# A change to a kernel

A Trainium2 kernel in Tile. Each change is traced through the code before it is run; then its result is given, and at the end why.

## The inputs

From the reference program:

~~~python
D_MODEL = 1024
BATCH = 1
SEQ = 512
DEPTH = 2
CHUNK = 64
Q_BLOCK = 128
RMS_EPS = 1e-6
ROPE_THETA = 500000.0
MLA_ROPE_THETA = 10000.0
MACARON_WEIGHT = 0.5
N_MOD = 9
D_FF = 2816
FOX_HEADS = 8
FOX_HD = 64
FOX_GATE_BIAS = 3.0
DSA_HEADS = 8
DSA_HD = 64
DSA_ROT = DSA_HD // 4
IDX_HEADS = 4
IDX_HD = 64
IDX_ROT = IDX_HD // 4
DSA_TOPK_MAX = 256
MLA_HEADS = 8
MLA_NOPE = 128
MLA_ROPE = 64
MLA_V = 128
MLA_Q_LORA = 384
MLA_KV_LORA = 256
MLA_DOWN = MLA_Q_LORA + MLA_KV_LORA + MLA_ROPE
HYB_SIZES = (FOX_HEADS * FOX_HD, FOX_HEADS * FOX_HD, FOX_HEADS * FOX_HD, FOX_HEADS,
             DSA_HEADS * DSA_HD, DSA_HEADS * DSA_HD, DSA_HEADS * DSA_HD,
             IDX_HEADS * IDX_HD, IDX_HEADS, IDX_HD)
HYB_IN = sum(HYB_SIZES)
HYB_OUT = FOX_HEADS * FOX_HD + DSA_HEADS * DSA_HD
N_EVEN = (DEPTH + 1) // 2
N_ODD = DEPTH // 2
D_FF_2 = 4 * D_MODEL
EPS = 1e-6
NEG_BIG = -1e30
M_HEADS = 4
M_DIM = D_MODEL // 16
M_WIDTH = M_HEADS * M_DIM
M_CONV = 4
M_CHUNK = 128
def setup_inputs(seed=0):
    out = dict(first_inputs(seed))
    for name, value in second_inputs(seed + 1).items():
        if name != "x":
            out[name + "_2"] = value
    return out
def setup_inputs(seed=0):
    import zlib
    import numpy as np
    out = dict(_drawn_inputs(seed))
    spreads = {}
    factors = {'norm_g': 5.083,
     'fox_b_f': 3.504,
     'mla_q_norm': 8.0,
     'mla_kv_norm': 8.0,
     'mlstm_norm_g_2': 8.0,
     'diff_q_norm_g_2': 7.515,
     'diff_k_norm_g_2': 7.57,
     'diff_subln_g_2': 4.37,
     'hgrn_lb_param_2': 3.283,
     'hgrn_norm_g_2': 8.0}
    for name, (base, spread) in spreads.items():
        noise = np.random.default_rng([zlib.crc32(name.encode()), seed]).standard_normal(out[name].shape)
        drawn = base * np.exp(spread * noise) if base else spread * noise
        out[name] = __import__('jax').numpy.asarray(drawn.astype(out[name].dtype))
    for name, factor in factors.items():
        out[name] = (out[name] * factor).astype(out[name].dtype)
    return out
~~~

## The kernel

This version passes the check below. Parts that the changes do not touch are left out, as marked.

~~~python
import math
from collections import deque
from contextlib import ExitStack
import numpy as np
import concourse.bass as bass
import concourse.tile as tile
from concourse import mybir
from concourse._compat import with_exitstack
F32 = mybir.dt.float32
F32R = mybir.dt.float32r
BF16 = mybir.dt.bfloat16
I32 = mybir.dt.int32
# ... lines 13 to 16 left out
PSUM = bass.MemoryType.PSUM
P = 128
S = 512
D = 1024
KD = D // P
NT = S // P
HALF = S // 2
FF = 2816
FF2 = 4096
EPS = 1e-6
# ... lines 27 to 89 left out
        for hi, lo, k0, kn, n in self.parts:
# ... lines 91 to 95 left out
        for hi, lo, k0, kn, n in self.parts:
# ... lines 97 to 101 left out
class Kern:
    def __init__(self, ctx, tc, A, out, upto=None):
        self.tc, self.nc, self.A, self.out, self.upto = tc, tc.nc, A, out, upto
        self.ctx = ctx
# ... lines 106 to 111 left out
        self.ps = pool("ps", space=PSUM)
        self.uid = 0
        self.pend = deque()
# ... lines 115 to 122 left out
    def nm(self, s="t"):
        self.uid += 1
        return f"{s}_{self.uid}"
    def pa(self, tag="a"):
        return self.ps.tile([P, 512], F32, tag=tag, name=self.nm("ps" + tag), bufs={"a": 5, "t": 2, "o": 1}[tag])
    def up_tile(self, tag, shape=(P, KD, S), dt=F32R):
        return self.up.tile(list(shape), dt, tag=tag, name=self.nm(tag))
    def ct(self, shape, dt=F32, name=None):
        return self.cp.tile(shape, dt, name=self.nm(name or "c"), tag=self.nm(name or "ct"))
    def act(self, out, in_, func, **k):
        i = None
        want = TABLE.get(func)
        if want is not None and want != self.table:
            i = self.nc.scalar.preload_act_table_set(want).ins
            for n in self.users:
                self.after(i, n)
            self.table, self.users, self.loader = want, [], i.name
        a = self.nc.scalar.activation(out, in_, func, **k)
        if want is not None:
            self.after(a.ins, self.loader)
            self.users.append(a.ins.name)
        return a
# ... lines 145 to 147 left out
    def add_w(self, key, src, kn, n, pieces=None, gap=False):
        per = max(1, PART // n)
# ... lines 150 to 168 left out
        self.plan.append(dict(kind="w", key=key, k0=0, kn=2 * len(blocks), n=n, src=[
            (2 * b, 2, 0, a.rearrange("(k p) n -> p k n", p=P)) for b, a in enumerate(blocks)]))
# ... lines 171 to 218 left out
    def get(self, key):
        ids = self.keys[key]
        while self.next_split <= ids[-1]:
            assert self._can_split(), (key, self.slots_used)
            self._split()
        w = Weights(0, 0)
        for i in ids:
            e = self.plan[i]
            w.parts.append((e["hi"], e["lo"], e["k0"], e["kn"], e["n"]))
        return w
    def rel(self, key):
        self.slots_used -= len(self.keys[key])
# ... lines 231 to 236 left out
    def flush(self):
        while self.pend:
            self.pend.popleft()()
    def mm(self, out, l, r, start, stop):
        self.nc.tensor.matmul(out, l, r, start=start, stop=stop)
# ... lines 242 to 245 left out
    def tr(self, out, in_):
        p = in_.shape[0]
        self.nc.tensor.transpose(out, in_, self.ident[:p, :p])
    def c(self, name):
        o, n = COLS[name]
        return self.cst[:, o:o + n]
    def ada_done(self, i, j, g, acc, row=False):
# ... lines 253 to 286 left out
        src = self.hT[:, j, half * HALF:(half + 1) * HALF]
# ... lines 288 to 308 left out
    def rstd(self, ps, dim, x, r, t, eps=EPS, dve=False):
        nc = self.nc
        if dve:
            nc.vector.tensor_scalar(x, ps, 1.0 / dim, eps, op0=ALU.mult, op1=ALU.add)
        b = dict(bias=self.eps) if eps else {}
        self.act(r, ps, AF.Ln, scale=1.0 / dim, **b)
        self.act(r, r, AF.Exp, scale=-0.5)
        self.act(t, r, AF.Square)
        if not dve:
            self.act(x, ps, AF.Identity, scale=1.0 / dim, **b)
        nc.vector.tensor_tensor(x, x, t, op=ALU.mult)
        nc.vector.scalar_tensor_tensor(r, x, -3.0, r, op0=ALU.add, op1=ALU.mult)
        return r
    def norm_fin(self, N, half, js=range(KD)):
        with self.tc.high_priority():
            self.norm_fin_(N, half, js)
    def norm_fin_(self, N, half, js):
        nc = self.nc
        assert N["n"][half] == KD
        sl = slice(half * HALF, (half + 1) * HALF)
# ... lines 329 to 349 left out
        for j in js:
            a = N["A"][:, j:j + 1]
            src = self.hT[:, j, sl]
# ... lines 353 to 362 left out
        if N["F"] is not None:
            r1 = nt("rstd")
            self.rstd(ps[:, :HALF], D, nt("nv"), r1, nt("nv"))
            for j in range(KD):
                src = self.hT[:, j, sl]
                nc.vector.scalar_tensor_tensor(src, src, N["F"][:, j:j + 1], r1, op0=ALU.mult, op1=ALU.mult)
    def u(self, k, t0=0, t1=S):
# ... lines 370 to 376 left out
    def proj(self, ps, w, c0, M, t0=0, t1=S, ks=range(KD)):
        for k in ks:
            self.mm3(ps[:M, t0:t1], w.at(k, c0, c0 + M), self.u(k, t0, t1), k == 0, k == KD - 1)
    def proj_tok(self, ps, w, n, t):
        for k in range(KD):
            self.mm3(ps[:, :n], self.u(k, t * P, (t + 1) * P), w.at(k, 0, n), k == 0, k == KD - 1)
    def out_group(self, key, nk, act, G, last, N):
        def run(w, c, dc, t0, t1):
            ps = self.pa("a" if (2 * c + dc) % 3 == 2 else "t")
            for k in range(nk):
                hi, lo = act(k)
                self.mm3(ps[:, t0:t1], w.at(k, dc * P, (dc + 1) * P), (hi[:, t0:t1], lo[:, t0:t1]),
                         k == 0, k == nk - 1)
            j = c * 2 + dc
            self.resid(ps[:, t0:t1], j, t0, t1, G)
            if last and N is not None:
                for half in range(2):
                    if t0 <= half * HALF and (half + 1) * HALF <= t1:
                        self.norm_sq(N, j, half)
            self.tick()
        if not last:
            for c in range(4):
                w = self.get(key + (c,))
                for dc in range(2):
                    yield lambda w=w, c=c, dc=dc: run(w, c, dc, 0, S)
                yield lambda c=c: self.rel(key + (c,))
# ... lines 403 to 410 left out
        for half in range(2):
# ... lines 412 to 420 left out
    def plan_ffn(self, i, jj, ada=()):
        A = self.A
        ada = [(a, k) for a in ada for k in range(KD)]
        st = dict(key=0, done=0)
        def mix():
# ... lines 426 to 430 left out
        for n in range(FF // 256):
# ... lines 432 to 436 left out
            if g is not None:
                f0, G = g * 8, (8, 8, 6)[g]
# ... lines 439 to 444 left out
        for k0 in (0, 4):
# ... lines 446 to 450 left out
    def run_ffn(self, i, jj, N, first=None):
        nc, tc = self.nc, self.tc
        with tc.tile_pool(name=self.nm("ffn"), bufs=1) as ph:
# ... lines 454 to 493 left out
            for n in range(FF // 256):
                unit(n)
                g = {4: 0, 8: 1, 10: 2}.get(n)
                if g is not None:
                    G = self.modv(i, 2 + 6 * jj)
# ... lines 499 to 502 left out
    def plan_mlp(self, l):
        A = self.A
# ... lines 505 to 510 left out
    def run_mlp(self, l, N):
        nc, tc = self.nc, self.tc
        with tc.tile_pool(name=self.nm("mlp"), bufs=1) as ph:
# ... lines 514 to 542 left out
            for n in range(FF2 // 256):
                unit(n)
                g = {4: 0, 8: 1, 12: 2, 15: 3}.get(n)
                if g is not None:
                    last = g == 3
# ... lines 548 to 551 left out
    def rope_tables(self, ph, pos, inv):
# ... lines 553 to 562 left out
        for bits in (8, 8, 8, None):
# ... lines 564 to 569 left out
            nc.vector.scalar_tensor_tensor(ang, n, -cst, ang, op0=ALU.mult, op1=ALU.add)
        lim = 3.1415925
        nc.vector.tensor_scalar(ang, ang, lim, -lim, op0=ALU.min, op1=ALU.max)
        self.act(Sn, ang, AF.Sin)
# ... lines 574 to 587 stand in the diff
        j = 0
        for i, f in enumerate(main):
            f()
            want = (i + 1) * m // n if n else m
            while j < want:
                side[j]()
                self.tick()
                j += 1
        while j < m:
            side[j]()
            self.tick()
            j += 1
    def transposes(self, e, PT, i):
        pt = self.pa("t")
# ... lines 602 to 608 left out
    def head_steps(self, T, soft, v, outrows, after, pb=2, getpt=None):
        st = {}
# ... lines 611 to 620 left out
    def pipeline(self, heads):
        out, prev = [], None
        for s, t, v in heads:
            if prev is None:
                out += [s[0], s[1], s[2], t[0], s[3], t[1]]
            else:
                pt, pv = prev
                out += [s[0], pt[2], s[1], pt[3], pv, s[2], t[0], s[3], t[1]]
            prev = (t, v)
        t, v = prev
        out += [t[2], t[3], v]
        return out
    def softmax(self, T, src, n, scale=1.0):
        nc = self.nc
        m = T("mx", 4, F32, (P, 1))
        nc.vector.tensor_reduce(m, src, op=ALU.max, axis=AX.X, negate=True)
# ... lines 637 to 642 left out
    def split_ps(self, T, ps, tag, bufs, out=None):
        hi, lo = out or (T(tag + "h", bufs, F32R), T(tag + "l", bufs, F32R))
        self.act(hi, ps, AF.Copy)
        self.nc.vector.tensor_tensor(lo, ps, hi.bitcast(F32), op=ALU.subtract)
        return hi, lo
    def plan_hybrid(self):
# ... lines 649 to 659 left out
        wo = self.A["hyb_w_out"][0]
# ... lines 661 to 673 left out
        for half in range(2):
# ... lines 675 to 679 left out
    def tok_groups(self, key, n, dst, c0):
        def g(t):
            if t == 0:
                self._wt = self.get(key)
            ps = self.pa("a")
            self.proj_tok(ps, self._wt, n, t)
            self.act(dst[:, t, c0:c0 + n], ps[:, :n], AF.Copy)
            if t == NT - 1:
                self.rel(key)
            self.tick()
        return [lambda t=t: g(t) for t in range(NT)]
    def chunk_group(self, key, fn):
        def g():
            w = self.get(key)
            ps = self.pa("a")
            self.proj(ps, w, 0, P)
            fn(ps)
            self.rel(key)
            self.tick()
        return g
    def run_hybrid(self, N):
        nc, tc = self.nc, self.tc
        assert not self.bg
        G = self.modv(0, 5)
        with tc.tile_pool(name="hyb", bufs=1) as ph:
# ... lines 705 to 709 left out
            iqs = [T("q", 2), T("k", 2)]
# ... lines 711 to 724 left out
            pt = self.pa("t")
            for t in range(NT):
                self.tr(pt[:, t * P:t * P + 76], sms[:76, t * P:(t + 1) * P])
            iw = T("iw", 1, F32, (P, NT, 4))
            nc.vector.tensor_scalar(iw, pt.rearrange("p (a b) -> p a b", b=P)[:, :, 72:76], 0.5, None, op0=ALU.mult)
            iqT = [T("L", 2), T("L", 2)]
            ikT = T("ik")
            ik2 = T("rs2")
            self.act(ik2[:64], sms[:64], AF.Copy)
# ... lines 734 to 742 stand in the diff
            def score(i, h):
                n = (i + 1) * P
                ps = self.pa("a")
                b = 64 * (h % 2)
                self.mm(ps[:, :n], iqT[h // 2][b:b + 64, i * P:(i + 1) * P], ikT[b:b + 64, :n], True, True)
                r = T("e", 4)
                self.act(r[:, :n], ps[:, :n], AF.Relu, scale=0.125)
# ... lines 750 to 763 left out
            qk = {}
            def fq(p):
                def f(ps):
                    qk["q", p] = T("q", 2)
                    self.act(qk["q", p], ps, AF.Copy, scale=0.125)
                return self.chunk_group(("fq", p), f)
            def fk(p):
                def f(ps):
                    qk["k", p] = T("k", 2)
                    self.act(qk["k", p], ps, AF.Copy)
# ... lines 774 to 780 left out
            mix = {}
            po = {}
# ... lines 783 to 795 left out
            def dsa_soft(h):
                def soft(i):
# ... lines 798 to 801 left out
                    if i == 0:
                        self.mm(ps[:, :n], self.identb, self.chunkb, False, True)
                        src = ps[:, :n]
                    else:
                        L = T("L", 2)
                        nc.vector.tensor_tensor(L[:, :n], ps[:, :n], M[:, i, :n], op=ALU.add)
                        src = L[:, :n]
# ... lines 809 to 812 left out
            def heads(p, soft, v, base):
                res = []
                for hh in range(2):
                    h = 2 * p + hh
                    def rows(hh=hh):
                        if hh == 0:
                            po["o"] = self.pa("o")
                        return po["o"][64 * hh:64 * hh + 64]
                    def after(hh=hh):
                        if hh == 1:
                            mix[base + p] = self.split_ps(T, po["o"], "mix", 6)
# ... lines 824 to 842 stand in the diff
                if p < 3:
                    main = [fq(p + 1), fk(p + 1)]
                    self.weave(main, heads(p, fox_soft, fv, 0))
                else:
                    side = heads(p, fox_soft, fv, 0)
                    k = len(side) // 2
                    for f in side[:k]:
# ... lines 850 to 854 left out
                    self.weave(self.tok_groups(("dv", 0), 256, dvt["v"], 0)
                               + self.tok_groups(("dv", 1), 256, dvt["v"], 256)
                               + [dq(0), dk(0)] + rope_steps(0), side[k:])
            dv = dvt["v"]
            N = N()
            for p in range(4):
                main = []
# ... lines 862 to 882 stand in the diff
        w, r = T("ra")[:n], T("rb")[:n]
        self.act(t, x, AF.Abs)
        self.act(t, t, AF.Exp, scale=-1.0)
        nc.vector.tensor_scalar(w, t, 1.0, None, op0=ALU.add)
        self.act(dst, w, AF.Ln)
        self.act(r, dst, AF.Exp, scale=-1.0)
        nc.vector.scalar_tensor_tensor(t, w, -1.0, t, op0=ALU.add, op1=ALU.subtract)
        nc.vector.tensor_tensor(t, t, r, op=ALU.mult)
        nc.vector.tensor_tensor(dst, dst, t, op=ALU.subtract)
        self.act(t, x, AF.Relu, scale=-1.0)
        nc.vector.tensor_tensor(dst, dst, t, op=ALU.add)
    def plan_mla(self):
        A = self.A
        wd, uq, ukv, wo = A["mla_w_down"][0], A["mla_w_uq"][0], A["mla_w_ukv"][0], A["mla_w_out"][0]
# ... lines 897 to 909 left out
    def run_mla(self, N):
        nc, tc = self.nc, self.tc
        G = self.modv(1, 5)
        with tc.tile_pool(name="mla", bufs=1) as ph:
# ... lines 914 to 921 left out
            def take(j, ps):
# ... lines 923 to 926 left out
                else:
                    sq = T("e", 4)
                    self.act(sq, ps, AF.Square)
                    nc.vector.tensor_tensor(acc, acc, sq, op=ALU.add)
            def apply(js, acc, dim, g):
# ... lines 932 to 938 stand in the diff
                    self.act(ch[:, j, :], v, AF.Copy)
                    nc.vector.tensor_tensor(cl[:, j, :], v, ch[:, j, :].bitcast(F32), op=ALU.subtract)
            for j in range(4):
                take(j, pss[j])
            w2 = self.get(("md", 2))
# ... lines 944 to 950 left out
            krs = T("rs")
            self.act(krs[:64], ps[:64], AF.Copy)
# ... lines 953 to 961 stand in the diff
            hd = {}
            g1 = self.up_tile("uh", (P, 2, 4, S))
            pts = self.up_tile("ul", (P, 2, NT, S), F32)
            def gq(h):
                def f():
                    w = self.get(("uq", h // 2))
                    ps = self.pa("a")
                    sub(ps, w, ((h % 2) * P, (h % 2) * P + P), 3, 0)
                    hd["qn", h] = T("qn", 4)
                    self.act(hd["qn", h], ps, AF.Copy)
                    self.tick()
                return f
            def gqr(p):
                def f():
                    w = self.get(("uq", p))
                    ps = self.pa("a")
                    sub(ps, w, (256, 384), 3, 0)
# ... lines 979 to 984 stand in the diff
            def gk(h):
                def f():
                    w = self.get(("ukv", h // 2))
                    ps = self.pa("a")
                    sub(ps, w, ((h % 2) * 256, (h % 2) * 256 + P), 2, 3)
                    hd["kn", h] = T("kn", 4)
                    nc.vector.tensor_copy(hd["kn", h], ps)
                    self.tick()
                return f
            def gv(p, t):
                def f():
                    w = self.get(("ukv", p))
                    if t == 0:
                        hd["v", p] = T("v", 2, F32, (P, NT, 256))
                    ps = self.pa("a")
                    for k in range(2):
                        self.mm3(ps[:, :256].rearrange("p (a b) -> p a b", b=P),
                                 (ch[:, 3 + k, t * P:(t + 1) * P], cl[:, 3 + k, t * P:(t + 1) * P]),
                                 w.at3(k, P, 256, 2, P), k == 0, k == 1)
                    self.act(hd["v", p][:, t, :], ps[:, :256], AF.Copy)
                    if t == NT - 1:
                        self.rel(("ukv", p))
                    self.tick()
# ... lines 1008 to 1014 stand in the diff
                def f(i):
                    n = (i + 1) * P
                    b = 64 * (h % 2)
                    ps = self.pa("a")
                    self.mm(ps[:, :n], hd["qn", h][:, i * P:n], hd["kn", h][:, :n], True, False)
                    self.mm(ps[:, i * P:n], self.identb, self.chunkb, False, False)
                    self.mm(ps[:, :n], hd["qr", h // 2][b:b + 64, i * P:n], kr[b:b + 64, :n], False, True)
                    e, rc = self.softmax(T, ps[:, :n], n, sc)
                    nc.vector.tensor_scalar(e[:, :n], e[:, :n], rc, None, op0=ALU.mult)
                    return e
                return f
            def heads(p):
                res = []
                for hh in range(2):
                    h = 2 * p + hh
                    def rows():
                        po["o"] = self.pa("o")
                        return po["o"]
                    def after(h=h):
# ... lines 1034 to 1047 stand in the diff
    def plan_mix2(self, l):
        w = self.A["w_in_2"][l]
        cols = lambda a, n: w[:, a:a + n]
        for key, a in (("hq", 2568), ("mq", 0), ("mk", 256), ("hf", 2824)):
            self.add_w((key, l), cols(a, 256), KD, 256)
        self.add_w(("mg", l), None, KD, 36, pieces=[(0, cols(1028, 4)), (32, cols(1024, 4))], gap=True)
        self.add_w(("hi", l), cols(3080, 256), KD, 256)
# ... lines 1055 to 1069 stand in the diff
            cc = slice(c * 256, (c + 1) * 256)
            self.add_rows(("wo2", l, 0, c), 256, [wo[0:256, cc], wo[768:1024, cc]])
        for c in range(4):
            self.add_w(("wo2", l, 1, c), wo[256:768, c * 256:(c + 1) * 256], 4, 256)
    def normblk(self, T, ps, mat, dim, gain, dst):
        nc = self.nc
        sq = T("nq", 2)
        self.act(sq, ps, AF.Square)
        def two():
            p2 = self.pa("t")
            self.mm(p2, self.c(mat), sq, True, True)
            self.rstd(p2, dim, T("ra"), sq, T("rb"))
            nc.vector.scalar_tensor_tensor(dst, ps, gain, sq, op0=ALU.mult, op1=ALU.mult)
        return two
    def split_sb(self, T, y, tags):
        hi, lo = (T(t, 4 if t == "hx" else 1, F32R) for t in tags)
        self.act(hi, y, AF.Copy)
        self.nc.vector.tensor_tensor(lo, y, hi.bitcast(F32), op=ALU.subtract)
        return hi, lo
# ... lines 1089 to 1092 left out
        self.act(t, t, AF.Exp, scale=-1.0)
        self.act(t, t, AF.Ln, bias=1.0)
        self.act(dst, ps, AF.Relu, scale=-1.0)
        nc.vector.tensor_tensor(t, t, dst, op=ALU.add)
        self.act(dst, t, AF.Exp, scale=-1.0)
        if times_x:
            nc.vector.tensor_tensor(dst, dst, ps, op=ALU.mult)
    def run_mix2(self, l, N):
        nc, tc = self.nc, self.tc
        with tc.tile_pool(name=f"mx{l}", bufs=1) as ph:
# ... lines 1103 to 1168 left out
            fx, sp, ig, t0 = T("e", 4)[:4], T("e", 4)[:4], T("e", 4)[:4], T("e", 4)[:4]
# ... lines 1170 to 1172 left out
            nF, g, Mr = fx, ig, t0
# ... lines 1174 to 1177 left out
            gs = T("gh", 1, F32R)
            gf = gs.bitcast(F32)
            nc.gpsimd.memset(gf, 0.0)
            self.act(gs[0:4], g, AF.Copy)
            nc.vector.tensor_tensor(gs[32:36], g, gf[0:4], op=ALU.subtract)
            hv, mv = T("hv", 1, F32, (P, NT, 256)), T("mv", 1, F32, (P, NT, 256))
# ... lines 1184 to 1196 stand in the diff
                    gate[x, c] = T("gate")
                    self.sigmoid(T, ps, gate[x, c], silu)
                return self.chunk_group((x, l, c), f)
            def hgrn(c):
# ... lines 1201 to 1244 left out
                def diag(t):
                    return t[:, 0:512].rearrange("p (t c) -> p t c", c=P)
                def tiles(a, b, sl):
                    ps = self.pa("a")
                    for t in range(NT):
                        self.mm(ps[:, t * P:(t + 1) * P], a[sl, t * P:(t + 1) * P], b[sl, t * P:(t + 1) * P], True, True)
                    return ps.rearrange("p (t c) -> p t c", c=P)
                def start_head(hh):
                    sl = slice(64 * hh, 64 * hh + 64)
                    AT = st["AT", hh] = T("PT", 2, F32, (P, NT * S))
# ... lines 1255 to 1269 left out
                def level(m):
                    d = T("hx", 4)
                    v = lambda t: t.rearrange("p (b m) -> p b m", m=2 * m)
                    B3 = v(B)
                    nc.vector.tensor_tensor(v(d), B3, B3[:, :, m - 1:m].to_broadcast([P, S // (2 * m), 2 * m]), op=ALU.subtract)
                    self.act(d, d, AF.Abs)
                    self.act(d, d, AF.Exp, scale=-1.0)
# ... lines 1277 to 1286 stand in the diff
                        self.mm(out[:, j * P:(j + 1) * P], v(j), AT[:, j * P:(j + 1) * P], j == 0, j == NT - 1)
                        if j < NT - 1:
                            w = (NT - 1 - j) * P
                            self.mm(out[:, (j + 1) * P:], v(j), AT[:, o:o + w], False, False)
                            o += w
                def pv(hh):
# ... lines 1293 to 1295 left out
                    if hh == 1:
                        st["y"] = T("nh")
                        st["n"] = self.normblk(T, po["o"], "blk", 64, self.hng[:, l:l + 1], st["y"])
                def fin():
                    st["n"]()
                    nc.vector.tensor_tensor(st["y"], st["y"], gate["hg", c], op=ALU.mult)
# ... lines 1302 to 1308 stand in the diff
                    b = 64 * (h % 2)
                    n = (i + 1) * P
                    wdt = max(n, 256)
                    pg = self.pa("a")
                    self.mm(pg[:, :wdt], self.sel8[:, h:h + 1].to_broadcast([P, P]), gs[:, :wdt], True, False)
                    self.mm(pg[:, i * P:n], self.identb, self.causal, False, True)
# ... lines 1315 to 1326 left out
            def mlstm(p):
                res, st = [], {}
                for hh in range(2):
                    h = 2 * p + hh
                    def rows(hh=hh):
                        if hh == 0:
                            po["o"] = self.pa("o")
                        return po["o"][64 * hh:64 * hh + 64]
                    def after(hh=hh):
# ... lines 1336 to 1362 stand in the diff
                    es = []
                    for c in range(2):
                        b = 64 * c
                        ps = self.pa("a")
                        self.mm(ps[:, :n], qk["aq", h][b:b + 64, i * P:n], qk["ak", h][b:b + 64, :n], True, False)
                        self.mm(ps[:, i * P:n], self.identb, self.causal, False, True)
# ... lines 1369 to 1375 left out
            av = {}
            def diff(hs):
                res = []
                for h in hs:
                    def rows():
                        po["o"] = self.pa("o")
# ... lines 1382 to 1402 stand in the diff
        nc, tc, A = self.nc, self.tc, self.A
        dma = nc.sync.dma_start
        self.cst = self.ct([P, KEEP], name="cst")
        self.lv = {m: self.ct([P, P], U8, name="lv") for m in LEVELS}
# ... lines 1407 to 1410 left out
        self.hT = self.ct([P, KD, S], name="hT")
        self.mods = self.ct([P, 18, KD], name="mods")
        self.ropeC, self.ropeS = self.ct([P, S], name="rC"), self.ct([P, S], name="rS")
# ... lines 1414 to 1421 left out
        self.lp = tc.tile_pool(name="late", bufs=1)
        ph = self.lp.__enter__()
        sp = tc.tile_pool(name="start", bufs=1)
# ... lines 1425 to 1428 left out
        st = [ph.tile([P, P], F32, name=f"st{i}", tag=f"st{i}") for i in range(4)]
# ... lines 1430 to 1458 left out
        self.sg, self.qg, self.kg = VB[:, 113:115], VB[:, 115:117], VB[:, 117:119]
        self.mng, self.hng = VB[:, 119:121], VB[:, 121:123]
        self.conv = VC
        def rows_t(s_, V, a, b):
            pt = self.pa("t")
# ... lines 1464 to 1469 left out
        for t_ in range(NT):
            for g in range(2):
                pt = self.pa("a")
# ... lines 1473 to 1476 left out
        for half in range(2):
# ... lines 1478 to 1494 left out
        for js in ((), range(4)):
# ... lines 1496 to 1503 left out
        T = {}
# ... lines 1505 to 1580 left out
    def rope_again(self, pos, inv):
        nc, tc = self.nc, self.tc
        with tc.tile_pool(name=self.nm("rp"), bufs=1) as ph:
            p = ph.tile([P, S], F32, name=self.nm("pos"))
            if pos:
                i = ph.tile([P, S], I32, name=self.nm("posi"))
                nc.scalar.dma_start(i, self.A["positions"].to_broadcast([P, S]))
                nc.vector.tensor_copy(p, i)
            else:
                nc.gpsimd.iota(p, pattern=[[1, S]], base=0, channel_multiplier=0, allow_small_or_imprecise_dtypes=True)
            self.rope_tables(ph, p, self.c(inv))
    def store(self):
        nc, tc = self.nc, self.tc
        with tc.tile_pool(name="st", bufs=1) as ph:
            for half in range(2):
                for g in range(2):
                    for t in (2 * half, 2 * half + 1):
                        o = ph.tile([P, 512], F32, tag="o", name=self.nm("o"), bufs=8)
                        pt = self.pa("a")
                        for k in range(4):
                            self.tr(pt[:, k * P:(k + 1) * P], self.hT[:, g * 4 + k, t * P:(t + 1) * P])
                        (nc.vector.tensor_copy if t % 2 else lambda a, b: self.act(a, b, AF.Copy))(o, pt)
                        nc.sync.dma_start(self.out[0, t * P:(t + 1) * P, g * 512:(g + 1) * 512], o)
    def run(self):
        steps = self.upto
        stages = ["ffn00", "hyb", "ffn01", "ffn10", "mla", "ffn11", "mix0", "mlp0", "mix1", "mlp1"]
        n = len(stages) if steps is None else steps
        on = lambda s: stages.index(s) < n
        self.plan_ffn(0, 0, [(0, 2), (0, 4), (0, 3), (0, 5), (0, 7), (0, 6), (0, 8)])
        if on("hyb"):
# ... lines 1611 to 1644 left out
            if on("mix0"):
                pass
        for l in range(2):
            if on(f"mix{l}"):
                self.run_mix2(l, nxt(f"mlp{l}", lambda l=l: self.norm_begin(self.n2[l])))
            if on(f"mlp{l}"):
                self.run_mlp(l, nxt("mix1", lambda: self.norm_begin(self.n1[1])) if l == 0 else (lambda: None))
        self.flush()
        self.store()
INS = ['x', 'c', 'positions', 'ada_w', 'ada_b', 'norm_g', 'ffn_w_gate', 'ffn_w_up', 'ffn_w_down', 'hyb_w_in',
       'fox_b_f', 'hyb_w_out', 'mla_w_down', 'mla_q_norm', 'mla_kv_norm', 'mla_w_uq', 'mla_w_ukv', 'mla_w_out',
       'final_g', 'norm1_g_2', 'w_in_2', 'mlstm_conv_w_2', 'mlstm_gate_b_2', 'mlstm_norm_g_2', 'diff_q_norm_g_2',
       'diff_k_norm_g_2', 'diff_lambda_2', 'diff_subln_g_2', 'hgrn_lb_param_2', 'hgrn_norm_g_2', 'w_out_2',
       'norm2_g_2', 'w_up_2', 'w_down_2']
@with_exitstack
def tile_block(ctx: ExitStack, tc, A, out, upto=None):
    Kern(ctx, tc, A, out, upto).run()
def kernel(**inputs):
# ... lines 1663 to 1666 left out
    for name in INS:
        a = np.ascontiguousarray(inputs[name])
        arrays[f"in_{name}_dram"] = a
        A[name] = nc.dram_tensor(f"in_{name}_dram", a.shape, mybir.dt.from_np(a.dtype), kind="ExternalInput").ap()
    arrays["in_const_dram"] = CONST
    A["const"] = nc.dram_tensor("in_const_dram", CONST.shape, F32, kind="ExternalInput").ap()
# ... lines 1673 to 1677 left out
~~~

## The check

Each version is built for the chip and then run in the instruction-level simulator with its race detector on. The run must end, and the outputs must be finite and agree with the reference within bounds. A version can fail by a data race, a semaphore race, a deadlock, NaN or inf, wrong values, a read of memory that it has not written, or a refusal by the build. The simulator fills memory that was never written with NaN and refuses most reads of bytes that still belong to an earlier tile. Tile gives a tile its slot at its first write; tiles of one tag take their slots in the order in which the code first writes them, while other ready work may be reordered; a deadlock over slots is found when the kernel is built.

## Change 1, to the kernel above

~~~diff
--- before.py
+++ after.py
@@ -574,14 +574,15 @@
         self.act(n, ang, AF.Sin, scale=0.5)
         self.act(n, n, AF.Square)
         nc.vector.tensor_scalar(C, n, -2.0, 1.0, op0=ALU.mult, op1=ALU.add)
-    def rope(self, T, src, dst, rot):
+    def rope(self, src, dst, rot):
         nc = self.nc
-        ps = self.pa("a")
-        a, b = T("ra"), T("rb")
-        nc.vector.tensor_tensor(b, src, self.ropeS, op=ALU.mult)
-        self.mm(ps, self.c(rot), b, True, True)
-        nc.gpsimd.tensor_tensor(a, src, self.ropeC, op=ALU.mult)
-        nc.vector.tensor_tensor(dst, ps, a, op=ALU.add)
+        nc.vector.tensor_tensor(dst, src, self.ropeS, op=ALU.mult)
+        nc.gpsimd.tensor_tensor(src, src, self.ropeC, op=ALU.mult)
+        def two():
+            ps = self.pa("a")
+            self.mm(ps, self.c(rot), dst, True, True)
+            nc.vector.tensor_tensor(dst, ps, src, op=ALU.add)
+        return two
     def weave(self, main, side):
         main, side = list(main), list(side)
         n, m = len(main), len(side)
@@ -734,9 +735,10 @@
             self.act(ik2[64:], sms[:64], AF.Copy)
             fv = T("fv", 1, F32, (P, NT, 512))
             main = self.tok_groups(("fv", 0), 256, fv, 0)
-            self.weave(main, [lambda: self.rope(T, iqs[0], iqT[0], "rot8"),
-                              lambda: self.rope(T, iqs[1], iqT[1], "rot8"),
-                              lambda: self.rope(T, ik2, ikT, "rot8")])
+            rot = []
+            ro = lambda src, dst: lambda: rot.append(self.rope(src, dst, "rot8"))
+            fin = lambda: rot.pop(0)()
+            self.weave(main, [ro(iqs[0], iqT[0]), ro(iqs[1], iqT[1]), fin, ro(ik2, ikT), fin, fin])
             sc = T("dv", 1, F32, (P, NT, S))
             M = T("M", 1, BF16, (P, NT, S))
             mx8 = T("mx8", 1, F32, (P, 8))
@@ -824,19 +826,20 @@
                     res.append(self.head_steps(T, soft(h), lambda j, h=h: v[:, j, h * 64:(h + 1) * 64], rows, after, 1))
                 return self.pipeline(res)
             def rope_steps(p):
-                return [lambda: self.rope(T, qk["dqs", p], qk["dq", p], "rot8"),
-                        lambda: self.rope(T, qk["dks", p], qk["dk", p], "rot8")]
+                return [lambda: qk["dqr", p](), lambda: qk["dkr", p]()]
             def dq(p):
                 def f(ps):
                     qk["dqs", p] = T("rs", 1)
                     self.act(qk["dqs", p], ps, AF.Copy, scale=0.125)
                     qk["dq", p] = T("q", 2)
+                    qk["dqr", p] = self.rope(qk["dqs", p], qk["dq", p], "rot8")
                 return self.chunk_group(("dq", p), f)
             def dk(p):
                 def f(ps):
                     qk["dks", p] = T("rs2", 1)
                     self.act(qk["dks", p], ps, AF.Copy)
                     qk["dk", p] = T("k", 2)
+                    qk["dkr", p] = self.rope(qk["dks", p], qk["dk", p], "rot8")
                 return self.chunk_group(("dk", p), f)
             dvt = {}
             for p in range(4):
@@ -862,21 +865,24 @@
                 if p < 3:
                     main += [dq(p + 1), dk(p + 1)] + rope_steps(p + 1)
                 if p < 2:
-                    main += [lambda c=c: self.wo_tile(("wo", 0, 0), c, lambda k: mix[k], G) for c in (2 * p, 2 * p + 1)]
+                    for c in (2 * p, 2 * p + 1):
+                        main += self.wo_tile(("wo", 0, 0), c, lambda k: mix[k], G)
                 self.weave(main,
                            heads(p, dsa_soft, dv, 4))
             for f in self.out_group(("wo", 0, 1), 4, lambda k: mix[4 + k], G, True, N):
                 f()
     def wo_tile(self, key, c, act, G):
-        w = self.get(key + (c,))
-        for dc in range(2):
+        def run(dc):
+            w = self.get(key + (c,))
             ps = self.pa("t")
             for k in range(4):
                 hi, lo = act(k)
                 self.mm3(ps, w.at(k, dc * P, (dc + 1) * P), (hi, lo), k == 0, k == 3)
             self.resid(ps, c * 2 + dc, 0, S, G)
             self.tick()
-        self.rel(key + (c,))
+            if dc == 1:
+                self.rel(key + (c,))
+        return [lambda: run(0), lambda: run(1)]
     def softplus_neg(self, T, x, t, dst):
         nc = self.nc
         n = x.shape[0]
@@ -932,7 +938,7 @@
                 ps = self.pa("o")
                 self.mm(ps, self.c("ones"), acc, True, True)
                 r = T("rb")
-                self.rstd(ps, dim, T("ra"), r, T("kr"))
+                self.rstd(ps, dim, T("ra"), r, T("e", 4))
                 for j in js:
                     v = T("e", 4)
                     nc.vector.scalar_tensor_tensor(v, cs[j], g[:, j - js[0]:j - js[0] + 1], r, op0=ALU.mult, op1=ALU.mult)
@@ -953,9 +959,9 @@
             self.act(krs[64:], ps[:64], AF.Copy)
             self.rel(("md", 2))
             self.tick()
+            kr = T("kr")
+            krr = self.rope(krs, kr, "rot32")
             apply([3, 4], acck, 256, self.kvg)
-            kr = T("kr")
-            self.rope(T, krs, kr, "rot32")
             def sub(ps, w, cols, ks, j0):
                 for k in range(ks):
                     self.mm3(ps, w.at(k, *cols), (ch[:, j0 + k, :], cl[:, j0 + k, :]), k == 0, k == ks - 1)
@@ -979,6 +985,7 @@
                     hd["qrs", p] = T("rs")
                     self.act(hd["qrs", p], ps, AF.Copy)
                     hd["qr", p] = T("qr", 2)
+                    hd["r", p] = self.rope(hd["qrs", p], hd["qr", p], "rot32")
                     self.rel(("uq", p))
                     self.tick()
                 return f
@@ -1008,7 +1015,7 @@
                 return f
             def groups(p):
                 return ([gq(2 * p), gq(2 * p + 1), gqr(p), gk(2 * p), gk(2 * p + 1),
-                         lambda: self.rope(T, hd["qrs", p], hd["qr", p], "rot32")] + [gv(p, t) for t in range(NT)])
+                         lambda: hd["r", p]()] + [gv(p, t) for t in range(NT)])
             mix, po = {}, {}
             sc = 192.0 ** -0.5
             def soft(h):
@@ -1034,14 +1041,15 @@
                         mix[h] = self.split_ps(T, po["o"], "mix", 4, (g1[:, 0, h], g1[:, 1, h]) if h < 4 else None)
                     res.append(self.head_steps(T, soft(h), lambda j, hh=hh, p=p: hd["v", p][:, j, hh * P:(hh + 1) * P], rows, after, getpt=lambda hh=hh: pts[:, hh]))
                 return self.pipeline(res)
-            for f in groups(0):
+            gs = groups(0)
+            for f in gs[:3] + [krr] + gs[3:]:
                 f()
             N = N()
             for p in range(4):
                 if p < 3:
                     main = groups(p + 1)
                 else:
-                    main = [lambda c=c: self.wo_tile(("wo", 1, 0), c, lambda k: mix[k], G) for c in range(4)]
+                    main = [f for c in range(4) for f in self.wo_tile(("wo", 1, 0), c, lambda k: mix[k], G)]
                 self.weave(main, heads(p))
             for f in self.out_group(("wo", 1, 1), 4, lambda k: mix[4 + k], G, True, N):
                 f()
@@ -1055,15 +1063,15 @@
         qk = lambda h: [self.add_w((x, l, h), cols(a + h * P, P), KD, P) for x, a in (("aq", 1032), ("ak", 1544))]
         one = lambda x, a, c: self.add_w((x, l, c), cols(a + c * P, P), KD, P)
         self.add_w(("mv", l), cols(512, 256), KD, 256)
+        qk(0)
         one("hg", 3336, 0)
-        qk(0)
+        qk(1)
         one("hg", 3336, 1)
-        qk(1)
         one("mo", 768, 0)
         self.add_w(("av", l, 0), cols(2056, 256), KD, 256)
         one("mo", 768, 1)
+        qk(2)
         self.add_w(("av", l, 1), cols(2312, 256), KD, 256)
-        qk(2)
         qk(3)
         wo = self.A["w_out_2"][l]
         for c in range(4):
@@ -1184,13 +1192,6 @@
             for f in self.tok_groups(("hi", l), 256, hv, 0):
                 f()
             mcol = T("mcol", 1, F32, (P, NT, 8))
-            pt = self.pa("t")
-            for t in range(NT):
-                for i, r in enumerate((Mr, sp)):
-                    self.tr(pt[:, t * 8 + 4 * i:t * 8 + 4 * i + 4], r[:, t * P:(t + 1) * P])
-            ptv = pt[:, :32].rearrange("p (a b) -> p a b", b=8)
-            nc.vector.tensor_scalar(mcol[:, :, 0:4], ptv[:, :, 0:4], -1.0, None, op0=ALU.mult)
-            self.act(mcol[:, :, 4:8], ptv[:, :, 4:8], AF.Exp, scale=-1.0)
             mix, po, gate = {}, {}, {}
             def ggate(x, c, silu):
                 def f(ps):
@@ -1277,10 +1278,18 @@
                     z = st["Z"] = T("hx", 4)
                     for x, h in ((k, slice(0, m)), (q, slice(m, 2 * m))):
                         nc.vector.tensor_tensor(v(z)[:, :, h], v(x)[:, :, h], v(d)[:, :, h], op=ALU.mult)
-                def lvmm(m, hh):
-                    z = st["Z"]
-                    ps = tiles(z, z, slice(64 * hh, 64 * hh + 64))
-                    nc.vector.copy_predicated(diag(st["AT", hh]), self.lv[m][:, None, :].to_broadcast([P, NT, P]), ps)
+                def lvmm(m):
+                    z, ps = st["Z"], self.pa("a")
+                    sec = lambda x: x.rearrange("p (b m) -> p b m", m=2 * m)[:, :, m:]
+                    for t in range(NT):
+                        for hh in range(2):
+                            zt = z[64 * hh:64 * hh + 64, t * P:(t + 1) * P]
+                            o = hh * 256 + t * 64
+                            self.mm(ps[:, o:o + 64].rearrange("p (b m) -> p b m", m=m), zt, sec(zt), True, True)
+                    mask = sec(self.lv[m])[:, None].to_broadcast([P, NT, 64 // m, m])
+                    for hh in range(2):
+                        at = st["AT", hh][:, 0:512].rearrange("p (t b m) -> p t b m", t=NT, m=2 * m)[:, :, :, m:]
+                        nc.vector.copy_predicated(at, mask, ps[:, hh * 256:hh * 256 + 256].rearrange("p (t b m) -> p t b m", t=NT, m=m))
                 def pvs(out, v, AT):
                     o = 512
                     for j in range(NT):
@@ -1302,7 +1311,7 @@
                     mix[2 + c] = self.split_sb(T, st["y"], (f"hq{c}", f"hk{c}"))
                 steps = [base, big, lambda: start_head(0), lambda: start_head(1)]
                 for m in LEVELS:
-                    steps += [lambda m=m: level(m), lambda m=m: lvmm(m, 0), lambda m=m: lvmm(m, 1)]
+                    steps += [lambda m=m: level(m), lambda m=m: lvmm(m)]
                 return steps + [lambda: pv(0), lambda: pv(1), fin]
             def ml_soft(h):
                 def soft(i):
@@ -1336,27 +1345,31 @@
                         if hh == 1:
                             st["y"] = T("nh")
                             st["n"] = self.normblk(T, po["o"], "blk", 64, self.mng[:, l:l + 1], st["y"])
+                            self.pend += [lambda: None, fin]
                     res.append(self.head_steps(T, ml_soft(h), lambda j, h=h: mv[:, j, h * 64:(h + 1) * 64], rows, after))
                 def fin():
                     st["n"]()
                     nc.vector.tensor_tensor(st["y"], st["y"], gate["mo", p], op=ALU.mult)
                     mix[p] = self.split_sb(T, st["y"], (f"mqk{p}", f"mqk{2 + p}"))
-                return self.pipeline(res) + [fin]
+                return res
             qk = {}
             def aqk(x, h):
                 st = {}
                 def f(ps):
                     st["y"] = T("as", 2)
                     st["n"] = self.normblk(T, ps, "blk", 64, (self.qg if x == "aq" else self.kg)[:, l:l + 1], st["y"])
+                def r():
+                    qk[x, h] = T(x, 2)
+                    st["r"] = self.rope(st["y"], qk[x, h], "rot8")
                 def g():
                     st["n"]()
-                def r():
-                    qk[x, h] = T(x, 2)
-                    self.rope(T, st["y"], qk[x, h], "rot8")
-                return self.chunk_group((x, l, h), f), g, r
-            def aqks(h):
+                    if h < 2:
+                        r()
+                return self.chunk_group((x, l, h), f), g, lambda: st["r"](), r
+            def aqks(h, *mid):
+                mid = list(mid)
                 q, k = aqk("aq", h), aqk("ak", h)
-                return [q[0], k[0], q[1], k[1], q[2], k[2]]
+                return [q[0], k[0], q[1], k[1]] + mid + [q[3], k[3]] * (h >= 2) + [q[2], k[2]]
             def df_soft(h):
                 def soft(i):
                     n = (i + 1) * P
@@ -1382,21 +1395,47 @@
                         return po["o"]
                     def after(h=h):
                         y = T("nh")
-                        self.normblk(T, po["o"], "ones", 128, self.sg[:, l:l + 1], y)()
-                        mix[4 + h] = self.split_sb(T, y, (("hB0", "hB1"), ("hx", "hx"), ("hq0", "hk0"), ("hq1", "hk1"))[h])
+                        n = self.normblk(T, po["o"], "ones", 128, self.sg[:, l:l + 1], y)
+                        def fin():
+                            n()
+                            mix[4 + h] = self.split_sb(T, y, (("hB0", "hB1"), ("hx", "hx"), ("hq0", "hk0"), ("hq1", "hk1"))[h])
+                        self.pend += [lambda: None, fin]
                     res.append(self.head_steps(T, df_soft(h), lambda j, h=h: av[h // 2][:, j, (h % 2) * P:(h % 2 + 1) * P], rows, after))
-                return self.pipeline(res)
-            self.weave(self.tok_groups(("mv", l), 256, mv, 0) + [ggate("hg", 0, True)] + aqks(0), hgrn(0))
-            self.weave([ggate("hg", 1, True)] + aqks(1), hgrn(1))
+                return res
+            mvs = self.tok_groups(("mv", l), 256, mv, 0)
+            for f in mvs[:2]:
+                f()
+            pt = self.pa("t")
+            for t in range(NT):
+                for i, r in enumerate((Mr, sp)):
+                    self.tr(pt[:, t * 8 + 4 * i:t * 8 + 4 * i + 4], r[:, t * P:(t + 1) * P])
+            ptv = pt[:, :32].rearrange("p (a b) -> p a b", b=8)
+            nc.vector.tensor_scalar(mcol[:, :, 0:4], ptv[:, :, 0:4], -1.0, None, op0=ALU.mult)
+            self.act(mcol[:, :, 4:8], ptv[:, :, 4:8], AF.Exp, scale=-1.0)
+            self.weave(mvs[2:] + aqks(0, ggate("hg", 0, True)), hgrn(0))
+            steps = self.pipeline(mlstm(0) + mlstm(1) + diff([0, 1]))
+            hg = hgrn(1)
+            fin = hg.pop()
+            hg[-1:] = [hg[-1], lambda: self.pend.extend([lambda: None, fin])]
+            side = hg[:-7] + [steps[0]] + hg[-7:-5] + [steps[1]] + hg[-5:-3] + [steps[2]] + hg[-3:]
+            q0, k0, q1, k1, gg, q2, k2 = aqks(1, ggate("hg", 1, True))
+            no = lambda: None
+            self.weave([q0, no, no, k0, q1, no, k1, no, gg, q2, k2, no], side)
             av[0] = T("hv", 1, F32, (P, NT, 256))
-            self.weave([ggate("mo", 0, False)] + self.tok_groups(("av", l, 0), 256, av[0], 0), mlstm(0))
-            self.weave([ggate("mo", 1, False)] + aqks(2)[:0], mlstm(1))
+            mo = self.tok_groups(("av", l, 0), 256, av[0], 0)
+            self.weave([ggate("mo", 0, False)] + mo, steps[3:22])
+            a2 = aqks(2)
+            self.weave([ggate("mo", 1, False)] + a2[:4], steps[22:41])
             av[1] = T("mv", 1, F32, (P, NT, 256))
-            self.weave(self.tok_groups(("av", l, 1), 256, av[1], 0) + aqks(2), diff([0, 1]))
+            self.weave(self.tok_groups(("av", l, 1), 256, av[1], 0) + a2[4:], steps[41:])
             N = N()
-            wo0 = lambda c: lambda: self.wo_tile(("wo2", l, 0), c, lambda k: mix[k], None)
-            self.weave(aqks(3) + [wo0(c) for c in range(4)], [])
-            self.weave([], diff([2, 3]))
+            wo = [f for c in range(4) for f in self.wo_tile(("wo2", l, 0), c, lambda k: mix[k], None)]
+            a3 = aqks(3)
+            self.weave(a3[:2] + wo[:2] + a3[2:4] + wo[2:4] + a3[4:6] + wo[4:5] + a3[6:], [])
+            self.weave(wo[5:7], self.pipeline(diff([2, 3])))
+            for f in wo[7:]:
+                f()
+            self.flush()
             for f in self.out_group(("wo2", l, 1), 4, lambda k: mix[4 + k], None, True, N):
                 f()
     def start(self):
~~~

### Trace

1. The hunks, in order.
- `rope`: drops `ra`/`rb`, writes `dst`, scales `src` in place on GpSimd, and defers the matmul and add to `two`, with a PSUM tile of tag "a".
- Hybrid index ropes: queued through `rot`.
- `rope_steps`, `dq`, `dk`: the first half moves into the chunk group.
- `wo_tile`: returns two closures on tag "t"; `rel` comes at `dc == 1`.
- `apply`: the scratch `T("kr")` becomes `T("e", 4)`; `kr` is started before `apply([3, 4], ...)`; `krr` runs later.
- `gqr`, `groups`: the same split for `qr`.
- `plan_mix2`: weight order changed.
- `mcol` block: moved after `mvs[:2]`.
- `lvmm`: one tag "a" tile serves both heads; matmuls have 64 columns; `copy_predicated` is strided.
- `mlstm`, `diff`: `fin` goes through `self.pend`; one joint pipeline.
- `aqk`, `aqks` and the mix2 schedule: reordered.

2. `rope`. Old result: `rot·(src·S) + src·C`. New: `dst = src·S`, `src = src·C`, `ps = rot·dst`, `dst = ps + src`. The value is the same. The VectorE read of `src` precedes the GpSimd overwrite in code, and Tile orders that pair by the tile's access history. Both GpSimd operands are SBUF tiles (`iqs`, `ik2`, `rs`, `rs2`, `as`, `krs`); the final add has one PSUM input. No printed line reads any `src` after it is scaled, apart from `two`. `ik2` and `krs` are copies of `sms` and `ps`, so the originals stay intact.

3. Index queue. Order: ro0, ro1, fin (pops 0), ro2, fin (pops 1), fin (pops 2). Three pushes, three pops, each after its push. `iqT` holds both "L" slots, as allocated by the unchanged line.

4. DSA ropes. `dq(p+1)` now first writes a "q" tile (2 slots) earlier. Live "q" tiles are `dq` p and `dq` p+1, so the slot needed is that of p−1, whose readers were all emitted in the previous weave. For `dq(0)` the slot needed is that of `fq` 2, finished at p=2. `rs` (1 slot) is read by `two` within the same `main`, before the next `dq`. These waits all point backwards in program order.

5. MLA. `kr` is now written before `apply([3, 4], ...)`. Had the scratch stayed `T("kr")`, its write would wait for `kr`'s release and close a cycle; the line `T("e", 4)` removes that. `krr` runs after `gs[:3]`, before any `soft` reads `kr`. Does `gqr(0)` collide with `krs`? Both use `T("rs")`. `hd["qrs", 0]` is written in `gs[2]`, while `krs` is last read in `krr`, emitted after it. With one slot the ScalarE copy into `qrs` waits for `krr`'s matmul and add. `krr` needs only `kr`, `krs` and a tag "a" slot; `gq`, `gq`, `gqr` and `krr` take four of the five. The later VectorE op on `qrs` belongs to a different tile from `krr`'s add, and ready work may be reordered, so no cycle is forced. The default slot count of `T` is in left-out lines; this remains a possible deadlock.

6. `wo_tile`. `get` is called twice per key; its `while self.next_split <= ids[-1]` loop does nothing the second time, and `rel` runs once. Each `ps` is a whole accumulation group, `k == 0` to `k == 3`.

7. `lvmm`, layout. Offsets are `o = hh * 256 + t * 64`. In issue order: (t0,h0) 0..63, (t0,h1) 256..319, (t1,h0) 64..127, (t1,h1) 320..383, and last (t3,h1) 448..511. The 512 fp32 columns fill 2048 bytes, exactly one bank. `sec(zt)` selects 128/(2m) blocks of m columns, 64 in all, matching the output view. The mask `[P, NT, 64 // m, m]` matches `at`: t=4, b=512/(4·2m)=64/m. All matmuls use `True, True` on disjoint columns; the flag clears bits and leaves data, so nothing is lost there. The first halves of `AT` are no longer written at this level; whether `self.lv[m]` is zero there is set in left-out lines. In `level`, `q` sits only in the second halves, which agrees with the selection.

8. `lvmm`, row tiles. Do the two heads write one bank from different row tiles? `zt = z[64 * hh:64 * hh + 64, ...]` is the stationary operand and `sec(zt)` the moving one, with K=64. The Trainium skill, "TensorE: Matmul & The Clock Gate", states that the row of the tile position follows the start partition of the operands and that matmuls on different row groups run concurrently, starting a few nanoseconds apart. So hh=0 uses row tile 0 and hh=1 row tile 64. M is 128 (`zt` has 128 columns), so both outputs cover partitions 0..127, all four quadrants of the bank of `ps`.

9. Ordering of those writes. The inner loop `for hh in range(2)` alternates the two row tiles back to back, eight matmuls and seven switches. Both read the same finished `z`, and nothing on another engine lies between them. Tile gives two TensorE instructions queue order only, which does not suffice across row tiles. The Trainium skill, "PSUM — Partial Sum Buffer", states that different row tiles may not access one bank at the same time, that software has to separate them, and that two such writes into one bank and quadrant raise the collision error from 4 fp32 columns up; these have 64. Disjoint columns give no protection. The old `lvmm(m, hh)` called `tiles`, which took a fresh `self.pa("a")` per head, so each row tile had its own tile; that separation went with the removed lines. This is a PSUM bank conflict at the first level of `hgrn(0)` in `mix0`.

10. Weight order in mix2. Consumption: mv, aq0, ak0, hg0, aq1, ak1, hg1, mo0, av0, mo1, aq2, ak2, av1, aq3, ak3, wo2. The plan lists the same sequence.

11. Pipeline counts. One head yields 9 steps in the middle, 6 at the start, and 3 close the list: six heads give 6+45+3 = 54. Head 1's `pv` sits at index 6+9+4 = 19, inside `steps[3:22]`; head 3's at 37, inside `steps[22:41]`. `ggate("mo", p)` is first in each weave, so the gate exists before `fin`. Diff head 0's `s[0]` is index 33; it needs `qk["aq", 0]`, made in the first weave. Its `pv` is index 46, after `av[0]` is filled. `av[1]` takes tag "mv" after head 3's `pv` at 37. `aqks(1, gate)` returns 4+1+2 = 7 items, matching the unpacking; `aqks(2)` returns 8.

12. Deferred `fin`. Tag "o" has one slot and `nh` is shared, so `fin` should be emitted before the next `rows()`. After index 19 the next `pv` is index 28, with a `tick` after each side step. The body of `tick` is left out, so how fast `pend` drains cannot be shown. `self.flush()` precedes the last `out_group`, which reads `mix[7]`. `mcol` is written before `steps[0]`.

13. Weighing. The slot questions of steps 5 and 12 could stop the build, but no printed line forces a cycle. The bank conflict of step 9 arises on every schedule, from consecutive matmuls in `lvmm`, and comes before any output comparison. The forecast is a failure by data race on the bank of `ps` in `lvmm`.

Verdict before the run: it fails with a data race (chance of passing: 14 in 100).

### Result

The version failed with a data race.

~~~text
PsumBankConflict: PSUM bank conflict (core 0): PE WRITE(psa_3303_17536) and the earlier PE WRITE(psa_3303_17536) both use PSUM bank 7, partitions 0-31, and nothing orders them: the earlier instruction is PE instruction #10305 and engine PE is only synchronized with PE instructions through #10272. PSUM collision: two Tensor Engine matmuls from different row tiles (stationary operands at SBUF partitions 0 and 64, tiling mode 64x128) write the same PSUM bank quadrant (partitions 0-127 and 0-127) without ordering. The PE array runs different row tiles of one tiling mode concurrently; on trn2 this is NRT error 1004 (PSUM_COLLISION) at 4 or more fp32 columns per matmul and silently wrong sums at 1-2 columns.
Prior Instruction I-17537 :  PE Matmult wait:S[DVE_49]>=2122 out=[dt.float32@psa_3303_17536_set:[[512, 128], [1, 64]]] in=[dt.float32@hx_3302_17533_set+32:[[512, 64], [64, 2], [1, 32]], dt.float32@hx_3302_17533_set:[[512, 64], [1, 128]]] start_tensor_calc=True stop_tensor_calc=True tile_size=(64, 128) tile_position=(0, 0) 
Current Instruction I-17538 :  PE Matmult out=[dt.float32@psa_3303_17536_set+256:[[512, 128], [1, 64]]] in=[dt.float32@hx_3302_17533_set+32800:[[512, 64], [64, 2], [1, 32]], dt.float32@hx_3302_17533_set+32768:[[512, 64], [1, 128]]] start_tensor_calc=True stop_tensor_calc=True tile_size=(64, 128) tile_position=(64, 0) 
~~~

## Trying a fix

Step 9 found it: PE instructions I-17537 and I-17538 are `lvmm`'s first two matmuls, operands at partitions 0 and 64, columns 0 and 256 of `psa_3303_17536`, bank 7. Each head needs its own tag "a" tile; the narrower matmuls and their alternation can stay.

~~~diff
--- before.py
+++ after.py
@@ -1280,15 +1280,15 @@
                         nc.vector.tensor_tensor(v(z)[:, :, h], v(x)[:, :, h], v(d)[:, :, h], op=ALU.mult)
                 def lvmm(m):
-                    z, ps = st["Z"], self.pa("a")
+                    z, ps = st["Z"], [self.pa("a"), self.pa("a")]
                     sec = lambda x: x.rearrange("p (b m) -> p b m", m=2 * m)[:, :, m:]
                     for t in range(NT):
                         for hh in range(2):
                             zt = z[64 * hh:64 * hh + 64, t * P:(t + 1) * P]
-                            o = hh * 256 + t * 64
-                            self.mm(ps[:, o:o + 64].rearrange("p (b m) -> p b m", m=m), zt, sec(zt), True, True)
+                            o = t * 64
+                            self.mm(ps[hh][:, o:o + 64].rearrange("p (b m) -> p b m", m=m), zt, sec(zt), True, True)
                     mask = sec(self.lv[m])[:, None].to_broadcast([P, NT, 64 // m, m])
                     for hh in range(2):
                         at = st["AT", hh][:, 0:512].rearrange("p (t b m) -> p t b m", t=NT, m=2 * m)[:, :, :, m:]
-                        nc.vector.copy_predicated(at, mask, ps[:, hh * 256:hh * 256 + 256].rearrange("p (t b m) -> p t b m", t=NT, m=m))
+                        nc.vector.copy_predicated(at, mask, ps[hh][:, 0:256].rearrange("p (t b m) -> p t b m", t=NT, m=m))
                 def pvs(out, v, AT):
                     o = 512
~~~

Two live PSUM tiles never share a bank, so each row tile writes its own bank and each copy reads columns 0 to 255 of its head's tile. The level now holds two of five tag "a" slots; with two held by pending `normblk` calls, that makes four. The failing version already built, so a slot deadlock is unlikely. A later conflict or wrong value that this stop hid is the larger risk. Chance of passing: 84 in 100.

The patched version passed the check.

The run confirms the cause and shows that the patched version builds and agrees with the reference; it was not run on a chip. The patch cures the fault: each row tile now has its own tile, with no wait added between the heads. It keeps the strided 64-column matmuls and their alternation, and gives up only the single PSUM tile for both heads. The slot count of four was not measured by the run.

## Why change 1 failed

The rule that decides the case comes from the Trainium skill, "PSUM — Partial Sum Buffer": different row tiles may not write one bank at the same time, and software must keep them apart. Before the change, `tiles` took a fresh `self.pa("a")` per head, so each row tile had its own PSUM tile.

A chip would be harmed (not run): the page reports error 1004 from 4 fp32 columns per matmul, and these matmuls have 64.

The trace in hindsight. The forecast was right. Steps 8 and 9 decided it, and both hold. Step 5 rested on the unprinted slot count of `T`, step 7 on the unprinted `self.lv[m]`, and step 12 on the unprinted `tick`. The message's operand shows m=32 and names no layer. The build found no slot cycle, which settles the deadlock doubts of steps 5 and 12. The patched version keeps the strided selection, which settles step 7's doubt for the check. The trace named no second fault, and the run of the patched version showed none.

To carry over. When matmuls are merged into one PSUM tile, compare the start partitions of their operands: different row tiles (here 0 and 64) that write the same bank and quadrant with no wait between them can collide even on disjoint columns. Tile adds no such wait between two TensorE writes, so give each row tile its own PSUM tile unless something else orders the writes.
